# A change to a kernel

A Trainium2 kernel in Tile. Each change is traced through the code before it is run; then its result is given, and at the end why.

## The inputs

From the reference program:

~~~python
D_MODEL = 2048
BATCH = 1
SEQ = 512
DEPTH = 1
DEC_BATCH = 8
DEC_SEQ = 4
PAST_LEN = 1024
PAGE_SIZE = 128
N_BRANCH = 4
BRANCH_W = D_MODEL // N_BRANCH
CHUNK = 128
A_GROUPS = 4
A_GDIM = BRANCH_W // A_GROUPS
CONV_W = 31
H_C = 4
HD = BRANCH_W // H_C
Q_BLOCK = 128
FORGET_BIAS = 3.0
N_MEM = 256
H_M = 4
HD_M = BRANCH_W // H_M
IN_COLS = 12 * BRANCH_W + H_C + N_BRANCH * D_MODEL
ALPHA = (2 * DEPTH) ** 0.25
BETA = (8 * DEPTH) ** -0.25
LN_EPS = 1e-5
kernel_name = 'hybrid_gated_fox_gmlp_conv_step'
_first_inputs = setup_inputs
_narrow_inputs = setup_inputs
~~~

The reference program's inputs, by name, type and shape:

~~~text
x_prompt: float32 [1, 512, 2048]
x_sample: float32 [8, 4, 2048]
mem_prompt: float32 [1, 256, 2048]
cache_k: float32 [1, 80, 128, 4, 128]
cache_v: float32 [1, 80, 128, 4, 128]
cache_logf: float32 [1, 80, 128, 4]
cache_mem_k: float32 [1, 8, 256, 4, 128]
cache_mem_v: float32 [1, 8, 256, 4, 128]
state_conv: float32 [1, 8, 30, 512]
page_table: int32 [8, 8]
w_in: float32 [1, 2048, 14340]
w_mem_k: float32 [1, 2048, 512]
w_mem_v: float32 [1, 2048, 512]
ln_v_g: float32 [1, 512]
ln_v_b: float32 [1, 512]
w_s: float32 [1, 4, 128, 128]
b_s: float32 [1, 4, 128]
w_dw: float32 [1, 31, 512]
b_dw: float32 [1, 512]
ln_c_g: float32 [1, 512]
ln_c_b: float32 [1, 512]
w_pw: float32 [1, 512, 512]
b_pw: float32 [1, 512]
b_f: float32 [1, 4]
w_branch: float32 [1, 4, 512, 2048]
w_out: float32 [1, 2048, 2048]
ln_g: float32 [1, 2048]
ln_b: float32 [1, 2048]
~~~

## The kernel

This version passes the check below. Parts that the changes do not touch are left out, as marked.

~~~python
from contextlib import ExitStack
import concourse.bass as bass
import concourse.tile as tile
from concourse import mybir
from concourse._compat import with_exitstack
F32 = mybir.dt.float32
F32R = mybir.dt.float32r
I32 = mybir.dt.int32
AF = mybir.ActivationFunctionType
ALU = mybir.AluOpType
AX = mybir.AxisListType
D = 2048
BW = 512
KT = D // 128
HALF = 272
# ... lines 16 to 26 left out
class Side:
# ... lines 28 to 31 left out
    def add(self, gen, chain):
        self.q[chain].append(gen)
        return gen
    def vector(self, n):
        for _ in range(n):
            if self.vec and next(self.vec, self) is self:
                self.vec = None
    def later(self, f):
        self.post.append(f)
    def flush(self):
        while self.post:
            self.post.pop(0)()
    def _run(self, c):
        try:
            return next(self.q[c][0])
        except StopIteration:
            self.q[c].pop(0)
    def step(self, n):
        n = list(n)
        for i in range(max(n)):
            for c in range(2):
                if i < n[c] and self.q[c] and self._run(c):
                    n[c] = 0
    def finish(self, *gens):
        for g in gens:
            for c in range(2):
                while g in self.q[c]:
                    self._run(c)
                    self.flush()
class Piece:
    def __init__(self, **kw):
        self.steps = (2, 1)
# ... lines 64 to 69 stand in the diff
    nc = tc.nc
    V, S, G, T, SP = nc.vector, nc.scalar, nc.gpsimd, nc.tensor, nc.sync
    const = ctx.enter_context(tc.tile_pool(name="const", bufs=1))
    big = ctx.enter_context(tc.tile_pool(name="big", bufs=1))
    acc_p = ctx.enter_context(tc.tile_pool(name="acc", bufs=4, space=bass.MemoryType.PSUM))
    dram = ctx.enter_context(tc.tile_pool(name="dram", bufs=1, space=bass.MemoryType.DRAM))
    ps_p = ctx.enter_context(tc.tile_pool(name="ps", bufs=4, space=bass.MemoryType.PSUM))
    cnt = [0]
    def nm(p):
        cnt[0] += 1
        return f"{p}{cnt[0]}"
    def slot(shape, dt=F32, n="slot"):
        return big.tile(shape, dt, tag="slot", bufs=18, name=nm(n))
    def kt_t(shape, dt=F32, n="kt"):
        return big.tile(shape, dt, tag="kt", bufs=3, name=nm(n))
    def s2(shape, dt=F32, n="s2"):
        return big.tile(shape, dt, tag="s2", bufs=5, name=nm(n))
    def st(shape, dt=F32, n="st"):
        return big.tile(shape, dt, tag="st", bufs=8, name=nm(n))
    def ps():
        return ps_p.tile([128, 512], F32, tag="ps", name=nm("ps"))
    def accb():
        return acc_p.tile([128, 512], F32, tag="acc", name=nm("acc"))
# ... lines 93 to 95 left out
    w_branch = I["w_branch"][0]
# ... lines 97 to 105 left out
    side = Side()
# ... lines 107 to 119 left out
    def tri(out, n, sign, op, fill):
        G.affine_select(out=out, in_=out, pattern=[[sign, n]], base=0, channel_multiplier=-sign,
                        compare_op=op, fill=fill)
    def consts_first():
        G.memset(ident, 0.0)
        G.affine_select(out=ident, in_=ident, pattern=[[-1, 128]], base=0, channel_multiplier=1,
                        compare_op=ALU.not_equal, fill=1.0)
    def consts_rest():
        pf = st([128, 1], n="pf")
        G.iota(pf, pattern=[[0, 1]], base=0, channel_multiplier=1, allow_small_or_imprecise_dtypes=True)
        G.dma_start(out=idx, in_=I["page_table"].rearrange("b g -> (b g)").partition_broadcast(128))
        G.memset(eps, EPS)
        V.memset(bf8, 0.0)
        G.dma_start(out=bf8[0:4], in_=I["b_f"].rearrange("o h -> h o"))
        G.memset(blku, 1.0)
        tri(blku, 32, 1, ALU.is_ge, 0.0)
        G.affine_select(out=blku, in_=blku, pattern=[[-4, 8], [0, 4]], base=0, channel_multiplier=1,
                        compare_op=ALU.is_ge, fill=0.0)
        V.tensor_copy(out=expd.rearrange("p (h y) -> p h y", h=4), in_=blku.unsqueeze(1).to_broadcast([32, 4, 32]))
        V.tensor_reduce(out=mhead, in_=ident.rearrange("p (h y) -> p h y", h=4), axis=AX.X, op=ALU.add)
        V.memset(ncr.bitcast(F32), 0.0)
        V.tensor_scalar(out=idx, in0=idx, scalar1=128.0, scalar2=pf, op0=ALU.mult, op1=ALU.add)
# ... lines 142 to 144 left out
    def t_mnew():
        for _ in range(6):
# ... lines 147 to 149 left out
        V.tensor_scalar(out=mnew, in0=b[:, 0:32], scalar1=-1.0, scalar2=-NEG, op0=ALU.add, op1=ALU.mult)
        yield
    def t_cconv():
        w = s2([124, 128], n="wdwr")
        G.dma_start(out=w, in_=I["w_dw"][0].rearrange("j (c p) -> (j c) p", p=128))
        c = s2([16, 128], n="cstr")
        for i, k in enumerate(("b_dw", "ln_c_g", "ln_c_b", "b_pw")):
            G.dma_start(out=c[4 * i:4 * i + 4], in_=I[k].rearrange("o (c p) -> (o c) p", p=128))
        for _ in range(4):
# ... lines 159 to 163 left out
        V.tensor_copy(out=t[:, 0:124], in_=b[:, 0:124])
        V.tensor_copy(out=t[:, 124:140], in_=b[:, 128:144])
# ... lines 166 to 170 left out
    def x_load(kg):
        a = slot([128, 4, 512], n="xr")
        xraw[kg] = a
        if kg:
            SP.dma_start(out=a, in_=xp[:, kg * 512:(kg + 1) * 512].rearrange("(j p) c -> p j c", p=128))
            return
        for p in pieces[0:2]:
            p.raw = big.tile([128, 2, 256], F32, tag="raw", bufs=5, name=nm("raw"))
        for k in range(4):
            SP.dma_start(out=a[:, :, k * 128:(k + 1) * 128],
                         in_=xp[:, k * 128:(k + 1) * 128].rearrange("(j p) c -> p j c", p=128))
            SP.dma_start(out=pieces[k // 2].raw[:, k % 2], in_=w_in[k * 128:(k + 1) * 128, Q_C:Q_C + 256])
    def xs_load(kg):
        xsraw[kg] = kt_t([16, 2, 512], n="xsr")
        SP.dma_start(out=xsraw[kg], in_=xs[:, kg * 512:(kg + 1) * 512].rearrange("(j p) c -> p j c", p=16))
    def split(hi, lo, src):
        S.activation(out=hi, in_=src, func=AF.Copy)
        V.tensor_tensor(out=lo, in0=src, in1=hi.bitcast(F32), op=ALU.subtract)
# ... lines 189 to 191 left out
    def x_make(kg, k):
        a, b = xraw[kg], xsraw[kg]
        if k == 0:
            xhl[kg] = (slot([128, 4, 2, HALF], F32R, n="xh"), slot([128, 4, 2, HALF], F32R, n="xl"))
        h, l = xhl[kg]
        for hf in range(2):
# ... lines 198 to 200 left out
            T.transpose(p[:, 256:272], b[:, hf, k * 128:(k + 1) * 128], ident[0:16, 0:16])
            split(h[:, k, hf, :], l[:, k, hf, :], p[:, 0:HALF])
    pieces = []
    def std_load(p):
        p.raw = big.tile([128, 2, 256], F32, tag="raw", bufs=5, name=nm("raw"))
        SP.dma_start(out=p.raw, in_=p.src.rearrange("(k p) c -> p k c", p=128))
    def std_conv(p):
        p.w = big.tile([128, 2, 2, 256], F32R, tag="whl", bufs=4, name=nm("whl"))
        split_later(p.w[:, 0], p.w[:, 1], p.raw)
    def mm_k(p, mv, c, k):
        if p.first and k == 0:
            p.st[c] = [accb() for _ in p.parts]
        for wp, mp in ((0, 0), (0, 1), (1, 0)):
            for i, (lo, hi) in enumerate(p.parts):
                T.matmul(out=p.st[c][i][:, 0:hi - lo], lhsT=p.w[:, wp, k, c * 128:(c + 1) * 128],
                         rhs=mv[mp][:, p.k0 + k, lo:hi],
                         start=(p.first or (c, i) == p.fresh) and k == 0 and wp == 0 and mp == 0,
                         stop=p.last and k == 1 and wp == 1, skip_group_check=p.fresh is not None)
    def std_mm(p):
        mv = p.mov()
# ... lines 221 to 226 stand in the diff
            for k in range(2):
                mm_k(p, mv, c, k)
            side.flush()
        if p.last:
            p.later = evac_col(p, 0)
    def evac_col(p, c):
        return [p.fn(c, i, p.st[c][i][:, 0:hi - lo]) for i, (lo, hi) in enumerate(p.parts)]
    def std_evac(p):
        for f in p.later + evac_col(p, 1):
            if f:
                f()
    def add_pair(src, movs, fn, done=None, parts=((0, HALF), (HALF, 2 * HALF)), steps=(2, 1), after=None):
        s = {}
        n = 2 * len(movs)
        for g in range(n):
            p = Piece(src=src[g * 256:(g + 1) * 256], mov=movs[g // 2], k0=2 * (g % 2), first=g == 0, last=g == n - 1,
                      st=s, fn=fn, load=std_load, conv=std_conv, mm=std_mm, parts=parts, steps=steps)
            if after and g % 2:
                p.after = after[g // 2]
            if p.last:
                def ev(p=p):
                    std_evac(p)
                    if done:
                        done()
                p.evac = ev
            pieces.append(p)
    sx = {}
    XSEL = {"P1": (0, 0), "P2": (1, 0), "P4": (1, 1)}
    SSEL = {"P5": 0, "P6": 1, "P7": 2, "P3": 3}
    def t_sx(kgs):
        for kg in kgs:
            sx[kg] = (slot([128, 2, 4, HALF], F32R, n="sh"), slot([128, 2, 4, HALF], F32R, n="sl"))
            (h11, h12, h21, h22), (l11, l12, l21, l22) = [
                [t.bitcast(F32).rearrange("p (j k) x t -> p j k x t", k=2)[:, :, k, x] for x in range(2) for k in range(2)]
                for t in xhl[kg]]
            tmp = kt_t([128, 2, 2, HALF], n="sxt")
            t1, t2 = tmp[:, 0], tmp[:, 1]
            for o, a, b, op, i in ((t1, h21, h22, ALU.add, None), (t2, l21, l22, ALU.add, None), (t1, t1, t2, ALU.add, 0),
                                   (t1, t1, h11, ALU.subtract, None), (t1, t1, l11, ALU.subtract, 1),
                                   (t1, h12, t1, ALU.subtract, None), (t1, t1, l12, ALU.add, 3),
                                   (t2, h11, h21, ALU.subtract, None), (t1, l11, l21, ALU.subtract, None),
                                   (t2, t2, t1, ALU.add, 2)):
                side.later(lambda o=o, a=a, b=b, op=op: V.tensor_tensor(out=o, in0=a, in1=b, op=op))
                yield 1
                if i is not None:
                    side.later(lambda o=o, i=i: split(sx[kg][0][:, :, i], sx[kg][1][:, :, i], o))
                    yield 1
    def s_load(p):
        if p.kind == "P1":
            n = 2 * len(p.kgs)
            for k in range(2):
                for c in range(2):
                    t = p.s["B", k, c] = s2([128, n, 128], n="sw")
                    SP.dma_start(out=t, in_=p.src[0:n * 256, c * 128:(c + 1) * 128]
                                 .rearrange("(i k p) c -> k p i c", k=2, p=128)[k])
    def s_conv(p):
        side.flush()
        b = p.s["B", 0, 0], p.s["B", 0, 1], p.s["B", 1, 0], p.s["B", 1, 1]
        src = {"P1": 0, "P5": 0, "P3": 3, "P6": 3, "P7": 1, "P2": 2, "P4": 2}[p.kind]
        p.w = big.tile([128, 2, 2 * len(p.kgs), 128], F32R, tag="whl", bufs=4, name=nm("whl"))
        split_later(p.w[:, 0], p.w[:, 1], b[src])
        def sub(o, x, y):
            side.later(lambda: V.tensor_tensor(out=b[o], in0=b[x], in1=b[y], op=ALU.subtract))
        if p.kind == "P1":
            sub(0, 1, 0)
        elif p.kind == "P5":
            sub(1, 3, 1)
        elif p.kind == "P3":
            sub(3, 3, 0)
        elif p.kind == "P2":
# ... lines 297 to 302 stand in the diff
            p.st[0], p.st[1] = [b_, a], [c_, d]
            s["gs"] = kt_t([128, 2, 2, HALF], n="gs")
        hf, c = {"P2": (0, 0), "P5": (0, 1), "P3": (0, 1)}.get(p.kind, (1, 0))
        acc = p.st[c][hf][:, 0:HALF]
        n = 2 * len(p.kgs)
        for i in range(n):
            kg, j = p.kgs[i // 2], i % 2
            for wp, mp in ((0, 0), (0, 1), (1, 0)):
                if p.kind in XSEL:
                    k, x = XSEL[p.kind]
                    mv = xhl[kg][mp][:, 2 * j + k, x]
                else:
                    mv = sx[kg][mp][:, j, SSEL[p.kind]]
                T.matmul(out=acc, lhsT=p.w[:, wp, i, :], rhs=mv,
                         start=p.kind in ("P1", "P2", "P5") and i == 0 and wp == 0 and mp == 0,
                         stop=i == n - 1 and wp == 1, skip_group_check=True)
        side.flush()
        gs = s["gs"]
        d = {"P1": gs[:, 0, 0, :], "P5": gs[:, 1, 1, :], "P6": gs[:, 1, 0, :]}.get(p.kind)
        if d is not None:
            S.activation(out=d, in_=acc, func=AF.Copy)
        elif p.kind == "P7":
            V.tensor_tensor(out=gs[:, 1, 1, :], in0=gs[:, 1, 1, :], in1=acc, op=ALU.add)
    def add_strassen(src, movs, fn, kgs, after=()):
        st_, s = {}, {}
        kinds = ("P1", "P5", "P6", "P3", "P7", "P2", "P4")
# ... lines 329 to 334 stand in the diff
        for g in rest:
            p = Piece(src=src[g * 256:(g + 1) * 256], mov=movs[g // 2], k0=2 * (g % 2), first=False, last=g == rest[-1],
                      st=st_, fn=lambda c, i, a: fn(c, i, a, s["gs"][:, c, i, :]), load=std_load, conv=std_conv,
                      mm=std_mm, parts=((0, HALF), (HALF, 2 * HALF)), fresh=(1, 1) if g == rest[0] else ())
# ... lines 339 to 345 stand in the diff
    def flat(hl):
        return [t.rearrange("p k x y -> p k (x y)") for t in hl]
    xmov = [lambda kg=kg: flat(xhl[kg]) for kg in range(4)]
    def add_proj(col, fn, done=None, **kw):
        for m in range(2):
            add_pair(w_in[:, col + m * 256:col + (m + 1) * 256], xmov,
                     lambda c, hf, a, m=m: fn(2 * m + c, hf, a), done if m == 1 else None, **kw)
    def tcols(j):
        return j // 2, (j % 2) * 128
    B = {}
    def blk(n):
        B[n] = slot([128, 4, 2, HALF], n=n)
        return B[n]
    def lazy(n):
        return B[n] if n in B else blk(n)
    tasks = {}
    def ev_qc(c, hf, a):
        S.activation(out=lazy("qc")[:, c, hf, :], in_=a, func=AF.Copy, scale=QS)
    def ev_kc(c, hf, a):
        V.tensor_copy(out=lazy("kc")[:, c, hf, :], in_=a)
    def ev_vc(c, hf, a):
        S.activation(out=lazy("vcT")[:, c, hf, :], in_=a, func=AF.Copy)
    def sample(src):
        sm = s2([128, 4, 32], n="sm")
        G.tensor_copy(out=sm.rearrange("p c (x y) -> p c x y", x=2), in_=src[:, :, :, 256:272])
# ... lines 371 to 380 left out
    def t_kout():
        sm = sample(B["kc"])
        for j in range(5):
# ... lines 384 to 388 left out
            SP.dma_start(out=O["ks"] if j == 4 else O["kp"][j * 128:(j + 1) * 128], in_=s[0:n])
            yield
    def t_vtok():
        v = slot([128, 2176], n="vt")
        B["vt"] = v[:, 0:2048].rearrange("p (j c) -> p j c", j=4)
        B["caus"] = v[:, 2048:2176]
        G.memset(B["caus"], 0.0)
        tri(B["caus"], 128, -1, ALU.is_ge, NEG)
        sm = sample(B["vcT"])
        for j in range(5):
# ... lines 399 to 403 left out
            SP.dma_start(out=O["vs"] if j == 4 else O["vp"][j * 128:(j + 1) * 128], in_=d)
            yield
    def f_load(p):
        p.raw = big.tile([128, 16, 4], F32, tag="raw", bufs=5, name=nm("raw"))
        SP.dma_start(out=p.raw, in_=w_in[:, F_C:F_C + 4].rearrange("(k p) c -> p k c", p=128))
# ... lines 409 to 411 left out
    def f_mm(p):
        p.acc = [accb(), accb()]
        for kt in range(KT):
            for mp in range(2):
                for hf in range(2):
                    T.matmul(out=p.acc[hf][0:8, 0:HALF], lhsT=p.w[:, kt, :],
# ... lines 418 to 420 left out
    def f_evac(p):
        zf = kt_t([8, 2, HALF], n="zf")
        for hf in range(2):
            V.tensor_scalar(out=zf[:, hf, :], in0=p.acc[hf][0:8, 0:HALF], scalar1=bf8, scalar2=None, op0=ALU.add)
        tasks["f"] = side.add(t_f(zf), 1)
    def t_f(zf):
        zs = s2([8, 2, 16], n="zs")
        V.tensor_copy(out=zs, in_=zf[:, :, 256:272])
# ... lines 429 to 441 left out
        V.tensor_scalar(out=a, in0=z, scalar1=-1.0, scalar2=None, op0=ALU.mult)
        V.tensor_tensor(out=a, in0=a, in1=z, op=ALU.max)
        S.activation(out=e, in_=a, func=AF.Exp, scale=-1.0)
        V.tensor_scalar(out=u, in0=e, scalar1=1.0, scalar2=None, op0=ALU.add)
        S.activation(out=l, in_=u, func=AF.Ln)
        yield
        V.tensor_scalar(out=m, in0=u, scalar1=1.0, scalar2=None, op0=ALU.is_equal)
        V.tensor_scalar(out=a, in0=u, scalar1=-1.0, scalar2=None, op0=ALU.add)
        V.tensor_tensor(out=a, in0=a, in1=m, op=ALU.add)
        V.reciprocal(out=a, in_=a)
        V.tensor_tensor(out=l, in0=l, in1=a, op=ALU.mult)
        V.tensor_tensor(out=l, in0=l, in1=m, op=ALU.add)
        V.tensor_tensor(out=l, in0=l, in1=e, op=ALU.mult)
        V.tensor_scalar(out=z, in0=z, scalar1=0.0, scalar2=None, op0=ALU.min)
        V.tensor_tensor(out=lf, in0=z, in1=l, op=ALU.subtract)
        SP.dma_start(out=O["lfp"].rearrange("(j p) h -> p j h", p=128), in_=lf[:, 0:4, :])
        SP.dma_start(out=O["lfs"], in_=lf[0:32, 4, :])
        yield
        tt = s2([128, 256], n="tri")
        G.memset(tt, 1.0)
# ... lines 462 to 468 left out
        V.tensor_copy(out=cq.rearrange("p j h -> p (j h)"), in_=b[:, 0:16])
        V.tensor_copy(out=tot.rearrange("p j h -> p (j h)"), in_=b[:, 16:32])
# ... lines 471 to 479 left out
        V.tensor_scalar(out=nt, in0=b[0:4], scalar1=-1.0, scalar2=None, op0=ALU.mult)
        for kh in range(2):
            ni = nt[:, kh * 256:(kh + 1) * 256]
            V.tensor_copy(out=ncr[64 * kh:64 * kh + 4], in_=ni)
            nh = kt_t([4, 256], F32R, n="nh")
# ... lines 485 to 487 left out
    def softmax(P, groups=1):
        nmx = st([128, 2], n="nmx")
        rs = st([128, 2], n="rs")
        V.tensor_reduce(out=nmx[:, 0:groups], in_=P, axis=AX.X, op=ALU.max, negate=True)
        for g in range(groups):
            S.activation(out=P[:, g], in_=P[:, g], func=AF.Exp, bias=nmx[:, g:g + 1], accum_out=rs[:, g:g + 1])
        def scale():
            V.reciprocal(out=rs[:, 0:groups], in_=rs[:, 0:groups])
            for g in range(groups):
                V.tensor_scalar(out=P[:, g], in0=P[:, g], scalar1=rs[:, g:g + 1], scalar2=None, op0=ALU.mult)
        return scale
    def t_attn_c():
        q, k, vt = B["qc"], B["kc"], B["vt"]
# ... lines 501 to 521 left out
        def st_t(h, qt):
            n = (qt + 1) * 128
            P = Ps.pop((h, qt))[0]
# ... lines 525 to 530 left out
        def st_v(h, qt):
            hf, o = tcols(qt)
            PT = PTs.pop((h, qt))
# ... lines 534 to 545 left out
            if 0 <= i - 2 < n:
                st_t(*jobs[i - 2])
                yield
            if i < n:
                st_s(*jobs[i])
                yield
    qscr = {k: dram.tile([32, 512], F32, name="q" + k) for k in ("qc", "qm")}
    S_ = {}
    def t_qtok(k):
        sm = sample(B[k])
        yield
        b = ps()
        tok_major(B[k], 4, b, sm)
        yield
        t = s2([32, 512], n="qt")
        V.tensor_copy(out=t, in_=b[0:32])
        SP.dma_start(out=qscr[k], in_=t)
        if k == "qc":
            side.vec = v_scores()
        yield
# ... lines 566 to 573 stand in the diff
        def load_page(n):
            if n < len(pages):
                k, b, pg, _ = pages[n]
                if k == "qc":
                    gpage(kr[:, n % 2], ck, b, pg)
                else:
                    SP.dma_start(out=kr[:, n % 2], in_=cmk[b, pg * 128:(pg + 1) * 128].rearrange("p h d -> p (h d)"))
        def load_q(i, t):
            if i < len(batches):
                k, b, _ = batches[i]
                r = b * 4 + t
                SP.dma_start(out=qb[:, t], in_=qscr[k][r:r + 1].rearrange("o c -> (o c)").partition_broadcast(128))
        load_page(0)
        for t in range(4):
            load_q(0, t)
        for _ in range(24):
            yield
        for n, (k, b, pg, i) in enumerate(pages):
            if k == "qm" and k not in S_:
                S_[k] = s2([128, 256], n="Lm")
            for t in range(4):
                for h in range(4):
                    o = pg * 128 + h * 32 + b * 4 + t
                    junk = S_["junk"] if "junk" in S_ else S_.setdefault("junk", ct([128, 128], n="junk"))
                    V.tensor_tensor_reduce(out=junk, in0=kr[:, n % 2, h * 128:(h + 1) * 128],
                                           in1=qb[:, t, h * 128:(h + 1) * 128], op0=ALU.mult, op1=ALU.add, scale=1.0,
                                           scalar=0.0, accum_out=S_[k][:, o:o + 1])
# ... lines 601 to 607 left out
            if pg == batches[i][2] - 1:
                done[k] += 1
                if done[k] == 8:
                    tasks["d" + k] = side.add(t_decode(k), 0)
    def t_new():
        while any(tasks["f"] in c for c in side.q):
            yield
        L = S_["qc"]
        prep = kt_t([128, 1088], n="prep")
# ... lines 617 to 619 left out
        V.tensor_tensor(out=t4, in0=b[:, 0:4], in1=mhead, op=ALU.mult)
        V.tensor_reduce(out=cqr, in_=t4, axis=AX.X, op=ALU.add)
        nl = prep[0:32, 0:128]
        V.tensor_scalar(out=nl.rearrange("p (h y) -> p h y", h=4),
                        in0=lf[0:32, 4, :].unsqueeze(2).to_broadcast([32, 4, 32]), scalar1=-1.0, scalar2=None,
                        op0=ALU.mult)
        qn = prep[:, 128:256].rearrange("p (h y) -> p h y", h=4)
        kn = prep[:, 256:384].rearrange("p (h y) -> p h y", h=4)
        for d, sr in ((qn, B["qc"]), (kn, B["kc"])):
# ... lines 629 to 634 left out
        V.scalar_tensor_tensor(out=L[:, NPG * 128:NPG * 128 + 32], in0=b[:, 0:32], scalar=cqr, in1=mnew, op0=ALU.add,
                               op1=ALU.add)
        yield
    def t_bias():
        L = S_["qc"]
        idxl = st([64, 1], I32, n="idxl")
        G.dma_start(out=idxl, in_=I["page_table"].rearrange("b (g o) -> (b g) o", o=1))
        gl = s2([64, 512], n="gl")
        G.indirect_dma_start(out=gl, out_offset=None, in_=clf,
                             in_offset=bass.IndirectOffsetOnAxis(ap=idxl[:, 0:1], axis=0))
        prep = kt_t([128, 1088], n="prep")
        ts = prep[:, 0:256]
        G.memset(ts, 1.0)
        tri(ts[:, 0:128], 128, -1, ALU.is_gt, 0.0)
        for _ in range(3):
# ... lines 650 to 654 left out
        V.tensor_copy(out=lp, in_=b[:, 0:256])
# ... lines 656 to 663 left out
        lv = L[:, 0:NPG * 128].rearrange("p (g y t) -> p g y t", g=NPG, t=4)
        V.tensor_tensor(out=lv, in0=lv,
                        in1=b[:, 0:256].rearrange("p (y g) -> p g y", g=NPG).unsqueeze(3).to_broadcast([128, NPG, 32, 4]),
                        op=ALU.add)
        yield 1
    def t_decode(k):
        q, L = B[k], S_[k]
        fox = k == "qc"
# ... lines 672 to 676 left out
        for kc in range(npg // pc):
            b = ps()
            for pg in range(pc):
                o = (kc * pc + pg) * 128
                T.transpose(b[:, pg * 128:(pg + 1) * 128], L[:, o:o + 128], ident)
            d = L[:, kc * pc * 128:(kc + 1) * pc * 128]
# ... lines 683 to 687 left out
        scale = softmax(L.rearrange("p (g n) -> p g n", g=1))
# ... lines 689 to 693 left out
        def load_v(i):
            if i < len(vo):
                g, pg = vo[i]
                vl[i] = slot([128, 4, 512], n="vr")
# ... lines 698 to 700 left out
                else:
                    SP.dma_start(out=vl[i], in_=cmv[4 * g:4 * g + 4, pg * 128:(pg + 1) * 128]
# ... lines 703 to 705 left out
        PT = (slot if fox else s2)([128, npg, 8, 32], n="PTs")
        G.memset(PT[:, :, :, 16:32], 0.0)
        for kc in range(npg // pc):
            b = ps()
            for pg in range(pc):
                o = (kc * pc + pg) * 128
                T.transpose(b[:, pg * 128:(pg + 1) * 128], L[:, o:o + 128], ident)
# ... lines 713 to 720 left out
        if fox:
            b = ps()
            T.transpose(b[0:32, 0:128], L[:, npg * 128:npg * 128 + 32], ident)
            PnT = s2([64, 8, 32], n="PnT")[32:64]
            G.memset(PnT[:, :, 16:32], 0.0)
# ... lines 726 to 735 left out
        for i, (g, pg) in enumerate(vo):
            if pg == 0:
                ob = ps()
            vr = vl.pop(i)
# ... lines 740 to 752 left out
            for _ in range(2):
# ... lines 754 to 756 left out
    def gpage(dst, src, b, pg):
        j = b * NPG + pg
        G.indirect_dma_start(out=dst, out_offset=None, in_=src,
# ... lines 760 to 763 left out
    def m_load(p):
        p.raw = big.tile([128, 512], F32, tag="raw", bufs=5, name=nm("raw"))
        SP.dma_start(out=p.raw, in_=p.src)
        if p.wi == 0 and p.kt % 2 == 0:
            if p.kt == 0:
                mem["ring"] = slot([128, 4, 2, 256], n="mr")
            t = mem["ring"][:, p.kt // 2 % 4]
            SP.dma_start(out=t, in_=memp[:, p.kt * 128:(p.kt + 2) * 128].rearrange("(j p) c -> p j c", p=128))
            mem["r"] = t
    def m_conv(p):
        p.w = big.tile([128, 2, 512], F32R, tag="whl", bufs=4, name=nm("whl"))
        split_later(p.w[:, 0], p.w[:, 1], p.raw)
        if p.wi == 0 and p.kt % 2 == 0:
            t = mem["ring"][:, p.kt // 2 % 4]
# ... lines 778 to 781 left out
            if p.kt == 0:
                mem["T"] = slot([128, 2, 2, 512], F32R, n="mT")
            m = mem["T"][:, p.kt // 2 % 2]
            split_later(m[:, 0], m[:, 1], b)
    def m_mm(p):
        side.step(p.steps if p.wi == 0 else (0, 0))
# ... lines 788 to 797 left out
    def m_evac(p):
        if p.wi == 0:
            B["mkv"] = slot([128, 2048], n="mkv")
            mem["k"] = [s2([128, 512], n="mk") for _ in range(2)]
            for j in range(2):
                S.activation(out=mem["k"][j], in_=mem["a", 0, j], func=AF.Copy)
                SP.dma_start(out=O["mkp"][j * 128:(j + 1) * 128], in_=mem["k"][j])
        else:
            for j in range(2):
                d = B["mkv"][:, 1024 + j * 512:1024 + (j + 1) * 512]
                V.tensor_copy(out=d, in_=mem["a", 1, j])
                SP.dma_start(out=O["mvp"][j * 128:(j + 1) * 128], in_=d)
# ... lines 810 to 815 left out
            tasks["am"] = side.add(t_attn_m(), 1)
    def t_attn_m():
# ... lines 818 to 828 left out
        def st_t(h, hf):
            P = Ps.pop((h, hf))[0]
# ... lines 831 to 838 left out
        def st_v(h, hf):
            PT = PTs.pop((h, hf))
# ... lines 841 to 853 left out
                st_t(*jobs[i - 2])
                yield
            if i < n:
                st_s(*jobs[i])
                yield
    def ev_gate(n, br, wait=()):
        tmp = {}
        def fn(c, hf, a):
            if br not in B:
                side.finish(*[tasks[t] for t in wait])
                B[br] = (slot([128, 4, 2, HALF], F32R, n="bh"), slot([128, 4, 2, HALF], F32R, n="bl"))
            if c % 2 == 0 and hf == 0:
                tmp[0] = kt_t([128, 2, 2, HALF], n="sg")
            sg = tmp[0][:, c % 2, hf, :]
            S.activation(out=sg, in_=a, func=AF.Sigmoid)
            V.tensor_tensor(out=sg, in0=a, in1=sg, op=ALU.mult)
            def rest():
                V.tensor_tensor(out=sg, in0=sg, in1=B[n][:, c, hf, :], op=ALU.mult)
                split(B[br][0][:, c, hf, :], B[br][1][:, c, hf, :], sg)
# ... lines 873 to 885 stand in the diff
                if not sgs:
                    sgs["gs"] = kt_t([128, 2, 2, HALF], n="gs")
# ... lines 888 to 909 stand in the diff
        S.activation(out=lazy("ua")[:, c, hf, :], in_=a, func=AF.Gelu_apprx_tanh)
    def t_a():
        cA = slot([128, 2176], n="cA")
        wsT = cA[:, 0:512]
        bsb = cA[:, 512:1024].rearrange("p (g t) -> p g t", g=4)
        lng, lnb = cA[:, 1024:1536], cA[:, 1536:2048]
        wsS = cA[0:32, 2048:2176].rearrange("p (g b t) -> p g b t", g=4, b=8)
        SP.dma_start(out=cA[:, 512:1024], in_=I["b_s"].rearrange("o g t -> (o g t)").partition_broadcast(128))
        SP.dma_start(out=lng, in_=I["ln_v_g"][0].partition_broadcast(128))
        SP.dma_start(out=lnb, in_=I["ln_v_b"][0].partition_broadcast(128))
        va = slot([128, 2176], n="vta")
        vt = va[:, 0:2048].rearrange("p (j c) -> p j c", j=4)
        stats = va[:, 2048:2088]
        vs = kt_t([32, 512], n="vsa")
        stt = stats[:, 0:30].rearrange("p (j s) -> p j s", j=5)
        mv = stats[:, 30:40].rearrange("p (j s) -> p j s", j=5)
        V.memset(mv, 1.0)
        rep = va[:, 2088:2120]
        V.tensor_copy(out=rep.rearrange("p (b t) -> p b t", b=8), in_=ident[:, 0:4].unsqueeze(1).to_broadcast([128, 8, 4]))
# ... lines 929 to 938 left out
        SP.dma_start(out=wr, in_=I["w_s"][0].rearrange("g t s -> t g s"))
        G.affine_select(out=wr, in_=wr, pattern=[[0, 4], [-1, 128]], base=0, channel_multiplier=1,
# ... lines 941 to 943 left out
        V.reciprocal(out=rstd, in_=rstd)
        yield
        for j in (4, 0, 1, 2, 3):
            n = 32 if j == 4 else 128
            d = vs if j == 4 else vt[:, j]
            V.scalar_tensor_tensor(out=d, in0=d, scalar=mv[0:n, j, 0:1], in1=lng[0:n], op0=ALU.subtract, op1=ALU.mult)
            V.scalar_tensor_tensor(out=d, in0=d, scalar=rstd[0:n, j:j + 1], in1=lnb[0:n], op0=ALU.mult, op1=ALU.add)
            if j == 4:
                SP.dma_start(out=O["chv"], in_=vs)
# ... lines 953 to 956 left out
        V.tensor_copy(out=wsT, in_=b)
# ... lines 958 to 963 left out
        V.tensor_copy(out=w4, in_=b[0:32, 0:16].rearrange("p (g t) -> p g t", g=4))
        for g in range(4):
            V.tensor_tensor(out=wsS[:, g], in0=w4[:, g].unsqueeze(1).to_broadcast([32, 8, 4]),
                            in1=blku.rearrange("p (b t) -> p b t", b=8), op=ALU.mult)
        yield
        while "ua_done" not in B:
            yield
        u = B["ua"]
        for j in range(4):
# ... lines 973 to 979 left out
            G.tensor_tensor(out=u[:, :, hf, o:o + 128], in0=t, in1=u[:, :, hf, o:o + 128], op=ALU.mult)
# ... lines 981 to 986 left out
        V.tensor_tensor(out=t, in0=b[:, 0:128].rearrange("p (g b t) -> p g b t", g=4, b=8),
                        in1=bsb[:, :, 0:4].unsqueeze(2).to_broadcast([128, 4, 8, 4]), op=ALU.add)
        uv = u[:, :, :, 256:272]
        V.tensor_tensor(out=uv, in0=t.rearrange("p g (x b) t -> p g x (b t)", x=2), in1=uv, op=ALU.mult)
# ... lines 991 to 993 left out
    def ev_bb(c, hf, a):
        if "hb" not in B:
            B["hb"] = slot([128, 4, 542], n="hb")
            V.memset(B["hb"][:, :, 0:30], 0.0)
            B["hs"] = kt_t([128, 4, 8, 34], n="hs")
        sg = s2([128, HALF], n="sb")
        S.activation(out=sg, in_=a, func=AF.Sigmoid)
        ab = B["ab"][:, c, hf, :]
        V.tensor_tensor(out=B["hb"][:, c, 30 + hf * 256:30 + (hf + 1) * 256], in0=ab[:, 0:256], in1=sg[:, 0:256],
                        op=ALU.mult)
        V.tensor_tensor(out=B["hs"][:, c, 4 * hf:4 * hf + 4, 30:34],
                        in0=ab[:, 256:272].rearrange("p (b t) -> p b t", b=4),
                        in1=sg[:, 256:272].rearrange("p (b t) -> p b t", b=4), op=ALU.mult)
    def t_b():
# ... lines 1008 to 1010 left out
        rr = [s2([120, 512], n="scr") for _ in range(2)]
        for g in range(2):
            SP.dma_start(out=rr[g], in_=sc[g * 120:(g + 1) * 120])
# ... lines 1014 to 1029 left out
        SP.dma_start(out=O["cvp"], in_=o)
        yield
        for g in range(2):
# ... lines 1033 to 1039 left out
            SP.dma_start(out=O["cvs"].rearrange("b i c -> (b i) c")[g * 120:(g + 1) * 120], in_=o)
            yield
        y = blk("yb")
        ys = s2([128, 4, 8, 4], n="ys")
        for t in range(4):
            tmp = kt_t([128, 4, 8, 31], n="cvt")
            V.tensor_tensor(out=tmp, in0=hs[:, :, :, t:t + 31],
                            in1=wdw.rearrange("p j c -> p c j").unsqueeze(2).to_broadcast([128, 4, 8, 31]), op=ALU.mult)
            V.tensor_reduce(out=ys[:, :, :, t], in_=tmp, axis=AX.X, op=ALU.add)
            yield
        for c in range(4):
            V.tensor_scalar(out=y[:, c, :, 256:272], in0=ys[:, c].rearrange("p (x b) t -> p x (b t)", x=2),
                            scalar1=cst[:, c:c + 1], scalar2=None, op0=ALU.add)
        yield
        for c in range(4):
            yv = y[:, c, :, 0:256]
            for j in range(31):
                hv = hb[:, c, j:j + 512].rearrange("p (x t) -> p x t", x=2)
                if j == 0:
                    V.tensor_scalar(out=yv, in0=hv, scalar1=wdw[:, 0, c:c + 1], scalar2=cst[:, c:c + 1], op0=ALU.mult,
                                    op1=ALU.add)
# ... lines 1061 to 1069 stand in the diff
            b = ps()
            for c in range(4):
                T.matmul(out=b[32 * c:32 * c + 32, 0:HALF], lhsT=jn[:, 0:32], rhs=src(c), start=True, stop=True)
            t = s2([128, HALF], n="jt")
            S.activation(out=t, in_=b[:, 0:HALF], func=AF.Copy)
            yield
            b = ps()
            T.matmul(out=b[:, 0:HALF], lhsT=jn, rhs=t, start=True, stop=True)
            return b
        rs = []
        for hf in range(2):
            yv = y[:, :, hf, :]
            b = yield from mean(lambda c: y[:, c, hf, :])
            V.tensor_tensor(out=yv, in0=yv, in1=b[:, 0:HALF].unsqueeze(1).to_broadcast([128, 4, HALF]),
                            op=ALU.subtract)
            sq = kt_t([128, 4, HALF], n="sq")
            S.activation(out=sq, in_=yv, func=AF.Square)
            yield
            b = yield from mean(lambda c: sq[:, c, :])
            r = s2([128, HALF], n="rs")
            S.activation(out=r, in_=b[:, 0:HALF], func=AF.Sqrt, bias=eps)
            V.reciprocal(out=r, in_=r)
            rs.append(r)
            yield
        B["yhl"] = (slot([128, 4, 2, HALF], F32R, n="yh"), slot([128, 4, 2, HALF], F32R, n="yl"))
        for hf in range(2):
            yv = y[:, :, hf, :]
            G.tensor_tensor(out=yv, in0=yv, in1=rs[hf].unsqueeze(1).to_broadcast([128, 4, HALF]), op=ALU.mult)
            sg = [None] * 4
            for c in range(5):
                if c < 4:
                    sg[c] = s2([128, HALF], n="ysg")
                    S.activation(out=sg[c], in_=y[:, c, hf, :], func=AF.Sigmoid, scale=cst[:, 4 + c:5 + c],
                                 bias=cst[:, 8 + c:9 + c])
                if c:
                    z = y[:, c - 1, hf, :]
                    V.tensor_scalar(out=z, in0=z, scalar1=cst[:, 3 + c:4 + c], scalar2=cst[:, 7 + c:8 + c], op0=ALU.mult,
                                    op1=ALU.add)
                    V.tensor_tensor(out=z, in0=z, in1=sg[c - 1], op=ALU.mult)
                    split_later(B["yhl"][0][:, c - 1, hf, :], B["yhl"][1][:, c - 1, hf, :], z)
                yield
    def ev_gb(c, hf, a):
        sg = s2([128, HALF], n="sg")
        S.activation(out=sg, in_=a, func=AF.Sigmoid)
        V.tensor_tensor(out=lazy("gb")[:, c, hf, :], in0=a, in1=sg, op=ALU.mult)
    def ev_pw(c, hf, a):
        if "brB" not in B:
            B["brB"] = (slot([128, 4, 2, HALF], F32R, n="bh"), slot([128, 4, 2, HALF], F32R, n="bl"))
        o = s2([128, HALF], n="pw")
        V.scalar_tensor_tensor(out=o, in0=a, scalar=B["cst"][:, 12 + c:13 + c], in1=B["gb"][:, c, hf, :], op0=ALU.add,
                               op1=ALU.mult)
        return lambda: split(B["brB"][0][:, c, hf, :], B["brB"][1][:, c, hf, :], o)
    hhl = [None] * 4
    def h_split(i):
        def go():
            hhl[i] = (slot([128, 4, 544], F32R, n="hh"), slot([128, 4, 544], F32R, n="hl"))
            for lo, n, hf, o in ((0, HALF, 0, 0), (HALF, 16, 1, 256), (288, 256, 1, 0)):
                split(hhl[i][0][:, :, lo:lo + n], hhl[i][1][:, :, lo:lo + n], hacc[i][:, :, hf, o:o + n])
        return go
    hmov = [lambda i=i: hhl[i] for i in range(4)]
    fin = {}
    def fin_x(g, j):
        def go():
            t = fin["x", g, j] = slot([128, D], n="xa")
            if j == 2:
                SP.dma_start(out=t[0:32], in_=xs)
            else:
                SP.dma_start(out=t, in_=xp[(2 * g + j) * 128:(2 * g + j + 1) * 128])
            if "st" not in fin:
                fin["st"] = slot([128, 3, 8, 6], n="fst")
        return go
    def fin_p(k):
        def go():
            fin[k] = slot([128, D], n=k)
            SP.dma_start(out=fin[k], in_=I[k][0].partition_broadcast(128))
        return go
    def ev_out(c, _, a):
        if c == 0:
            fin["y"] = kt_t([128, 2, 288], n="yT")
# ... lines 1149 to 1153 left out
    def t_out(m, y):
        yield 1
        for j in range(3):
# ... lines 1157 to 1161 left out
            V.scalar_tensor_tensor(out=x, in0=x, scalar=ALPHA, in1=b[0:n, 0:256], op0=ALU.mult, op1=ALU.add)
# ... lines 1163 to 1166 left out
    def t_ln(tiles, rest=0):
# ... lines 1168 to 1182 left out
        for g, j in tiles:
            n, mv, r = par[g, j]
            x = fin["x", g, j]
            for q in range(4):
                w = slice(q * 512, (q + 1) * 512)
                xq, lg, lb = x[0:n, w], fin["ln_g"][0:n, w], fin["ln_b"][0:n, w]
                V.scalar_tensor_tensor(out=xq, in0=xq, scalar=mv[0:n, 0:1], in1=lg, op0=ALU.subtract, op1=ALU.mult)
                V.scalar_tensor_tensor(out=xq, in0=xq, scalar=r[0:n], in1=lb, op0=ALU.mult, op1=ALU.add)
                d = O["ys"][:, w] if j == 2 else O["yp"][(2 * g + j) * 128:(2 * g + j + 1) * 128, w]
                (SP if rest or q % 2 == 0 else S).dma_start(out=d, in_=xq)
                for _ in range(rest):
# ... lines 1194 to 1196 left out
    def o_load(p):
        p.raw = big.tile([128, 512], F32, tag="raw", bufs=5, name=nm("raw"))
        SP.dma_start(out=p.raw, in_=w_out[p.kt * 128:(p.kt + 1) * 128, p.nb * 512:(p.nb + 1) * 512])
    def o_conv(p):
        if p.nb < 3 or p.kt < LATE or p.kt >= 12:
            p.w = big.tile([128, 2, 512], F32R, tag="whl", bufs=4, name=nm("whl"))
        else:
            if p.kt % 2 == 0:
                oacc["w"] = slot([128, 2, 2, 512], F32R, n="wo")
# ... lines 1206 to 1214 left out
    def o_evac(nb, j):
        x = fin["x", 1, j][:, nb * 512:(nb + 1) * 512]
        V.scalar_tensor_tensor(out=x, in0=x, scalar=ALPHA, in1=oacc[nb, j], op0=ALU.mult, op1=ALU.add)
        V.bn_stats(out=fin["st"][:, j, nb], in_=x)
    held = []
    def o_mm(p):
# ... lines 1221 to 1224 left out
        else:
            held.append(p)
        side.flush()
    def o_last(p):
# ... lines 1229 to 1236 left out
        for _ in ln:
            pass
        o_evac(3, 1)
        for _ in t_ln(((1, 1),)):
            pass
    def qc_done():
        side.add(t_qtok("qc"), 1)
    def kc_done():
        tasks["ko"] = side.add(t_kout(), 1)
        side.add(t_new(), 1)
    def vc_done():
        tasks["vt"] = side.add(t_vtok(), 1)
        tasks["ac"] = side.add(t_attn_c(), 1)
    def qm_done():
        side.add(t_qtok("qm"), 0)
    add_proj(Q_C, ev_qc, qc_done)
    fp = Piece(load=f_load, conv=f_conv, mm=f_mm, last=True)
    fp.evac = lambda: f_evac(fp)
    pieces.append(fp)
    add_proj(K_C, ev_kc, kc_done)
    add_proj(V_C, ev_vc, vc_done)
    add_proj(Q_M, ev_qm, qm_done)
    for kt in range(KT):
        for wi, w in enumerate(("w_mem_k", "w_mem_v")):
            p = Piece(load=m_load, conv=m_conv, mm=m_mm, wi=wi, kt=kt, last=kt == KT - 1, src=I[w][0][kt * 128:(kt + 1) * 128])
            if kt == KT - 1:
# ... lines 1263 to 1288 stand in the diff
    for nb in range(4):
        for kt in range(KT):
            p = Piece(load=o_load, conv=o_conv, mm=o_mm, nb=nb, kt=kt, last=kt == KT - 1)
            if p.last:
# ... lines 1293 to 1304 stand in the diff
        marks["out"] + 6: fin_x(0, 2),
        marks["out"] + 16: fin_p("ln_g"),
        marks["out"] + 24: fin_p("ln_b"),
        marks["out"] + 44: fin_x(1, 0),
        marks["out"] + 52: fin_x(1, 1),
    }
    with tc.manual_schedule():
        n = len(pieces)
        for i, p in enumerate(pieces):
            p.i = i
        nload, nconv = 0, 0
        def load():
            nonlocal nload
            pieces[nload].load(pieces[nload])
            nload += 1
        def conv():
            nonlocal nconv
            pieces[nconv].conv(pieces[nconv])
            nconv += 1
            while nload < min(nconv + 4, n):
# ... lines 1325 to 1335 left out
        for p in pieces[0:2]:
            p.w = big.tile([128, 2, 2, 256], F32R, tag="whl", bufs=4, name=nm("whl"))
        def first(k):
            p = pieces[k // 2]
            split(p.w[:, 0, k % 2], p.w[:, 1, k % 2], p.raw[:, k % 2])
        x_make(0, 0)
        first(0)
        x_load(3)
        for j, (i, k) in enumerate(seq):
            if j + 1 < len(seq):
                x_make((j + 1) // 4, (j + 1) % 4)
            if j < 3:
                first(j + 1)
            if k == 1:
                conv()
            for c in range(2):
                mm_k(pieces[i], pieces[i].mov(), c, k)
            side.flush()
            if j == 15:
                consts_rest()
            if j == 3:
                xs_load(3)
        pieces[7].later = evac_col(pieces[7], 0)
        tasks["mn"] = side.add(t_mnew(), 1)
        for i in range(8, n):
            p = pieces[i]
            if i and pieces[i - 1].evac:
                pieces[i - 1].evac()
            if i in at:
# ... lines 1365 to 1371 stand in the diff
        side.finish(*side.q[0])
        side.finish(*[g for q in side.q for g in list(q)])
_INS = ["x_prompt", "x_sample", "mem_prompt", "cache_k", "cache_v", "cache_logf", "cache_mem_k", "cache_mem_v",
        "state_conv", "page_table", "w_in", "w_mem_k", "w_mem_v", "ln_v_g", "ln_v_b", "w_s", "b_s", "w_dw", "b_dw",
        "ln_c_g", "ln_c_b", "w_pw", "b_pw", "b_f", "w_branch", "w_out", "ln_g", "ln_b"]
_OUTS = [(1, 512, 2048), (8, 4, 2048),
         (1, 1, 512, 4, 128), (1, 1, 512, 4, 128), (1, 1, 512, 4), (1, 1, 30, 512),
         (1, 1, 256, 4, 128), (1, 1, 256, 4, 128),
         (1, 8, 4, 4, 128), (1, 8, 4, 4, 128), (1, 8, 4, 4), (1, 8, 30, 512), (1, 8, 4, 512)]
def kernel(**inputs):
    import numpy as _np
    import concourse.bacc as _bacc
    import concourse.tile as _tile
    from concourse import mybir as _mybir
    from concourse.bass_utils import run_bass_kernel_spmd as _run
    nc = _bacc.Bacc("TRN2", target_bir_lowering=False, num_devices=1)
    arrays, ins, outs = {}, {}, []
    for name in _INS:
        a = _np.ascontiguousarray(inputs[name])
        arrays[f"in_{name}_dram"] = a
        ins[name] = nc.dram_tensor(f"in_{name}_dram", a.shape, _mybir.dt.from_np(a.dtype), kind="ExternalInput").ap()
    for i, shape in enumerate(_OUTS):
        outs.append(nc.dram_tensor(f"out_{i}_dram", shape, _mybir.dt.float32, kind="ExternalOutput").ap())
# ... lines 1395 to 1413 left out
~~~

## The check

Each version is built for the chip and then run in the instruction-level simulator with its race detector on. The run must end, and the outputs must be finite and agree with the reference within bounds. A version can fail by a data race, a semaphore race, a deadlock, NaN or inf, wrong values, a read of memory that it has not written, or a refusal by the build. The simulator fills memory that was never written with NaN and refuses most reads of bytes that still belong to an earlier tile. Tile gives a tile its slot at its first write; tiles of one tag take their slots in the order in which the code first writes them, while other ready work may be reordered; a deadlock over slots is found when the kernel is built.

## Change 1, to the kernel above

~~~diff
--- before.py
+++ after.py
@@ -64,6 +64,7 @@
         self.after = None
         self.evac = None
         self.fresh = None
+        self.pre = None
         self.__dict__.update(kw)
 @with_exitstack
 def hybrid_step(ctx: ExitStack, tc: tile.TileContext, I, O):
@@ -221,6 +222,8 @@
         n = p.steps
         if marks["dw"] <= p.i < marks["pw"] and pieces[p.i - 1].last:
             n = (n[0], 0)
+        elif marks["dw"] <= p.i < marks["pw"]:
+            n = (n[0], 2)
         side.step(n)
         side.vector(rate(p.i))
         for c in range(2):
@@ -297,6 +300,7 @@
             sub(2, 2, 3)
     def s_mm(p):
         side.step(p.steps)
+        side.vector(1)
         s = p.s
         if p.kind == "P1":
             a, b_, c_, d = [accb() for _ in range(4)]
@@ -329,6 +333,8 @@
         order = ("P1", "P5", "P3", "P6", "P7", "P2", "P4")
         new = [Piece(src=src, kgs=kgs, kind=k, s=s, st=st_, load=s_load, conv=s_conv, mm=s_mm, steps=(1, 1), last=False,
                      whole=len(kgs) == len(movs)) for k in order]
+        for p in new[1::2]:
+            p.steps = (1, 0)
         for p, k in zip(new, kinds):
             p.mm = lambda _, q=[n for n in new if n.kind == k][0]: s_mm(q)
         rest = [g for g in range(2 * len(movs)) if g // 2 not in kgs]
@@ -339,7 +345,7 @@
             if p.last:
                 p.evac = lambda p=p: std_evac(p)
             new.append(p)
-        for p, f in zip(new[6:], after):
+        for p, f in zip(new[6:], after or ()):
             p.after = f
         pieces.extend(new)
         return s
@@ -566,8 +572,9 @@
     def v_scores():
         batches = [("qc", b, NPG) for b in range(3)] + [("qm", b, 2) for b in range(8)] + \
                   [("qc", b, NPG) for b in range(3, 8)]
-        S_["qc"] = kt_t([128, 1056], n="L")
-        kr = kt_t([128, 2, 512], n="kr")
+        lk = slot([128, 2176], n="lk")
+        S_["qc"] = lk[:, 0:1056]
+        kr = lk[:, 1056:2080].rearrange("p (j c) -> p j c", j=2)
         qb = slot([128, 4, 512], n="qb")
         pages = [(k, b, pg, i) for i, (k, b, n) in enumerate(batches) for pg in range(n)]
         done = {"qc": 0, "qm": 0}
@@ -873,13 +880,27 @@
             return rest
         return fn
     hacc = [None] * 4
+    hscr = [dram.tile([128, 2, 2, HALF], F32, name=f"h{m}") for m in range(8)]
+    behind = []
     def ev_str(c, hf, a, gs):
         if (c, hf) != (0, 1):
             V.tensor_tensor(out=gs, in0=gs, in1=a, op=ALU.add)
             a = gs
         S.activation(out=gs, in_=a, func=AF.Sigmoid)
-    def add_gates(i, br, first, afters=None, strassen=()):
-        sgof = {}
+    def add_gates(i, br, place, afters=None, strassen=()):
+        sgof, hof, ring = {}, {}, {}
+        def h_load(m):
+            if place == 1:
+                if m == 0:
+                    ring[0] = slot([128, 2, 2, 2, HALF], n="hr")
+                hof[m] = ring[0][:, m % 2]
+            else:
+                if m % 2 == 0:
+                    hacc[m // 2] = slot([128, 4, 2, HALF], n="h")
+                hof[m] = hacc[m // 2][:, 2 * (m % 2):2 * (m % 2) + 2]
+            SP.dma_start(out=hof[m], in_=hscr[m])
+        def h_store(m):
+            behind.append((3, lambda: SP.dma_start(out=hscr[m], in_=hof[m])))
         for m in range(8):
             sgof[m] = {}
             def ev_sig(c, hf, a, sgs=sgof[m]):
@@ -888,22 +909,23 @@
                 S.activation(out=sgs["gs"][:, c, hf, :], in_=a, func=AF.Sigmoid)
             def ev_prod(c, hf, a, m=m):
                 gs = sgof[m]["gs"]
-                mt = 2 * m + c
-                if hacc[mt // 4] is None:
-                    hacc[mt // 4] = slot([128, 4, 2, HALF], n="h")
-                hd = hacc[mt // 4][:, mt % 4, hf, :]
                 s = gs[:, c, hf, :]
-                if first:
-                    V.tensor_tensor(out=hd, in0=a, in1=s, op=ALU.mult)
+                V.tensor_tensor(out=s, in0=a, in1=s, op=ALU.mult)
+                if place:
+                    hd = hof[m][:, c, hf, :]
+                    G.tensor_tensor(out=hd, in0=hd, in1=s, op=ALU.add)
                 else:
-                    V.tensor_tensor(out=s, in0=a, in1=s, op=ALU.mult)
-                    G.tensor_tensor(out=hd, in0=hd, in1=s, op=ALU.add)
+                    hof[m] = gs
             col = GATE + i * D + m * 256
+            k = len(pieces)
             if m in strassen:
                 sgof[m] = add_strassen(w_in[:, col:col + 256], xmov, ev_str, (0, 1), afters if m == 7 else ())
             else:
                 add_pair(w_in[:, col:col + 256], xmov, ev_sig, after=afters if m == 7 else None)
-            add_pair(w_branch[i, :, m * 256:(m + 1) * 256], [lambda: flat(B[br])], ev_prod)
+            if place:
+                pieces[k].pre = lambda m=m: h_load(m)
+            add_pair(w_branch[i, :, m * 256:(m + 1) * 256], [lambda: flat(B[br])], ev_prod,
+                     (lambda m=m: h_store(m)) if place < 2 else None)
     def ev_va(c, hf, a):
         S.activation(out=lazy("va")[:, c, hf, :], in_=a, func=AF.Gelu_apprx_tanh)
     def ev_ua(c, hf, a):
@@ -1061,9 +1083,10 @@
                 else:
                     V.scalar_tensor_tensor(out=yv, in0=hv, scalar=wdw[:, j, c:c + 1], in1=yv, op0=ALU.mult,
                                            op1=ALU.add)
-                if j % 2:
-                    yield
+                yield
         del B["hb"], B["hs"]
+        while "gb_on" not in B:
+            yield 1
         jn = s2([128, 128], n="jn")
         V.memset(jn, 1.0 / 128)
         def mean(src):
@@ -1263,26 +1286,28 @@
                 p.evac = lambda p=p: m_evac(p)
             pieces.append(p)
     marks = {}
+    STR = {3: range(8), 2: range(1, 7), 1: range(8)}
     add_proj(V_A, ev_va, lambda: tasks.__setitem__("a", side.add(t_a(), 0)))
     add_proj(U_A, ev_ua, lambda: B.__setitem__("ua_done", 1))
     add_proj(G_A, ev_gate("ua", "brA", ("a",)))
     marks["gates"] = len(pieces)
-    add_gates(0, "brA", True)
+    add_gates(0, "brA", 0)
     add_proj(G_M, ev_gate("qm", "brM", ("am", "dqm")))
-    add_gates(3, "brM", False)
+    marks["gm"] = len(pieces)
+    add_gates(3, "brM", 1, strassen=STR[3])
     marks["conv"] = len(pieces)
     add_proj(A_B, ev_ab)
     add_proj(B_B, ev_bb, lambda: tasks.__setitem__("b", side.add(t_b(), 1)))
     marks["dw"] = len(pieces) + 8
     add_proj(G_C, ev_gate("qc", "brC", ("ac", "dqc")))
-    add_gates(2, "brC", False)
+    add_gates(2, "brC", 1, strassen=STR[2])
+    marks["gb"] = len(pieces)
     add_proj(G_B, ev_gb)
     marks["pw"] = len(pieces)
     for m in range(2):
         add_pair(I["w_pw"][0][:, m * 256:(m + 1) * 256], [lambda: flat(B["yhl"])],
                  lambda c, hf, a, m=m: ev_pw(2 * m + c, hf, a))
-    marks["last"] = len(pieces)
-    add_gates(1, "brB", False, [h_split(0), h_split(1), h_split(2)], range(2, 8))
+    add_gates(1, "brB", 2, [h_split(0), h_split(1), h_split(2)], STR[1])
     marks["out"] = len(pieces)
     for m in range(8):
         add_pair(w_out[:, m * 256:(m + 1) * 256], hmov, ev_out, done_out(m), parts=((0, 288),), steps=(1, 1))
@@ -1293,12 +1318,13 @@
                 p.evac = lambda p=p: o_last(p)
             pieces.append(p)
     def rate(i):
-        return 4 if i < marks["gates"] else 5
+        return 4 if marks["gm"] <= i < marks["conv"] and STR[3] else 5
     at = {
         marks["conv"]: lambda: side.add(t_cconv(), 1),
         marks["pw"]: lambda: side.finish(tasks["b"]),
-        marks["last"]: lambda: tasks.__setitem__("sx", [side.add(t_sx((g,)), 1 - g) for g in (0, 1)]),
-        marks["last"] + 20: lambda: side.finish(*tasks["sx"]),
+        marks["gates"] + 55: lambda: tasks.__setitem__("sx", side.add(t_sx((0, 1)), 0)),
+        marks["gm"]: lambda: side.finish(tasks["sx"]),
+        marks["gb"]: lambda: B.__setitem__("gb_on", 1),
         marks["out"] + 1: h_split(3),
         marks["out"] + 3: fin_x(0, 0),
         marks["out"] + 4: fin_x(0, 1),
@@ -1365,7 +1391,15 @@
                 at[i]()
             while nconv <= min(i + 3, n - 1):
                 conv()
+            if p.pre:
+                p.pre()
             p.mm(p)
+            for _ in range(len(behind)):
+                n_, f = behind.pop(0)
+                if n_:
+                    behind.append((n_ - 1, f))
+                else:
+                    f()
             if p.after:
                 p.after()
         pieces[-1].evac()
~~~

### Trace

1. The hunks in order.
- `Piece` gains `pre`.
- `std_mm` takes 2 steps of chain 1 in `dw..pw`.
- `s_mm` gains `side.vector(1)`, and odd Strassen pieces get steps (1,0).
- `after or ()` admits None.
- `L` and `kr` leave tag kt (3 slots) for one slot-tag tile `lk`.
- `hscr` adds eight DRAM tiles, with `behind` as a delay list.
- `add_gates` spills sums to DRAM (place 0), uses a two-half ring `hr` (place 1) or `hacc` (place 2).
- `t_b` yields at every tap and waits for `gb_on`.
- `STR` sets Strassen use in branches 3, 2 and 1.
- `rate` and `at` change, and the main loop runs `pre` and `behind`.

2. Piece numbers. A projection is 16 pieces and the mem part 32. Q, f, K, V, Q_M, mem, V_A, U_A and G_A end at 144, so `gates` = 145. Place 0 costs 8 × (8+2) = 80, to 224. G_M is 225 to 240 and `gm` = 241. A Strassen column block has 7+4+2 = 13 pieces, so branch 3 is 241 to 344 and `conv` = 345. `dw` = 385 and G_C ends at 392. Branch 2 is 2×10+6×13 = 98, to 490. `gb` = 491, `pw` = 507, branch 1 is 511 to 614, `out` = 615.

3. `lk`: the tile has 2176 columns. L takes 0:1056, which is NPG·128+32 with NPG = 8. kr takes 1056:2080, that is 2×512. The views are disjoint and inside the tile. L's users slice and rearrange it, which an access pattern allows. Closed.

4. Spill order. Is `hscr[m]` written before it is read? For m=0 of place 0, `ev_prod` sets `hof[m] = gs`. The evacuation runs at the start of the next piece, and `done` appends `(3, ...)`. The loop `behind.append((n_ - 1, f))` counts 3, 2, 1, 0, so the store is emitted three iterations after that one. The m=7 store falls near piece 228. Branch 3's load of m=0 is at 241, and its m=7 load is later. Branch 3's last store is near 348 and branch 2's first load is at 393. Branch 2's last is near 494 and branch 1 starts at 511. Every store precedes its load in code, and the tile framework adds the wait for DRAM tiles, as it does for `qscr`. The Trainium skill's DMA page says that one queue does not order a dependent DMA, so that semaphore is what counts. Closed.

5. Lambdas. `m=m` is bound in `pre`, in `done` and in `ev_prod`. `place`, `hof` and `ring` are per call. `hof[m]` is per m, so a delayed store reads the right view.

6. Does the ring half get overwritten early? h_load(2) uses half 0 again, at the first piece of m=2. Store 0 is emitted three pieces after the first piece of m=1, and m=1 has at least 10 pieces. The load is later in code and waits for the store. `[128,2,2,HALF]` matches `hscr` in shape. The G add has SBUF operands only, `hd` and `s`. Both are legal on GPSIMD.

7. Do the DRAM tiles share one slot? The pool has bufs=1. `qscr` keeps `qqc` live past the write of `qqm`, since batches 3 to 7 of qc come after qm, and that version passes. Distinct names therefore get distinct storage, and h0 to h7 do too.

8. The sum. Branch 0 writes product to `s` and stores it; branches 3 and 2 add and store; branch 1 adds into `hacc[m // 2]`. Block m covers rows 2m and 2m+1, so `2 * (m % 2)` puts rows 2m, 2m+1 in `hacc[(2m)//4]`, as before. `h_split(3)` at `out`+1 follows the last product. Closed.

9. Strassen sums exist in time? `t_sx` is queued at 200 on chain 0, and `side.finish(tasks["sx"])` runs at 241 before `p.mm`. `s_conv` only reads weights, so the earliest sx read is P5 at 242. Its closure reads `kg` late, but each `yield 1` ends the chain's turn and a flush follows, so `kg` has not moved. Closed.

10. Slot tag, 18 buffers. Around 200 the long-lived tiles are xhl 8, sx 4, qc, qb, lk, qm and brA 2: 18 exactly if `mkv` is free. The dqm task is ahead of t_sx on chain 0 if scores reach 40 pages by then. At 233 brM replaces brA, still 18. At 241 qm is last read by the evacuation before `p.pre`, so `hr` takes its place: 18.

11. Does decode of qc then find slots? It needs `PT` and at least one `vr`. `qb` is free once the scores end. With 16 score steps a page (yields are in lines left out), 24+1280 = 1304 steps are needed from about piece 19. At 5 a piece to 240 that gives about 1110 if the memory pieces also step, which is left out. Branch 3 gives 6·4+7 = 31 per block, so the scores would end near 322. The live set then is xhl 8, sx 4, qc, lk, brM 2, hr = 17, one free. The decode's transposes and waits come before `vr` and `PT`; near 345 to 348 brM and hr go, which leaves 4. This is close, and its exact spacing stands in lines left out. If the memory pieces do not step, the scores end near 366 and there is room. No cycle is shown.

12. Later peaks. Branch 2: xhl 8, sx 4, brC 2, hr, hb, yb = 17. G_B: xhl 8, sx 4, yb, yhl 2, gb, and hr until its store = 17. `pw` adds brB 2, with yb and hr done: 8+4+2+1+2 = 17. Branch 1: 8+4+2+4 = 18 at m=6. The splits start after P4's piece, when sx and xhl 0 and 1 (8 slots) are last read, and three pairs need 6. Closed.

13. s2, five buffers: Strassen weights hold four at once. In branch 2 `STR[2]` omits m=0 and m=7, so rr and ys of `t_b` have pieces 377 to 402 to pass, and `jn` comes only after `gb_on`, when the weights are gone. In branch 3 qm's tasks were finished at G_M. qc's decode takes `PnT`, which fits as the fifth, but a second s2 tile of that decode alongside would not; its position again depends on the lines left out.

14. kt, three buffers: L and kr gave up two. A place-0 `gs` lives until its store, while the next `gs` is first written about eight pieces on. One is free for `t_sx`. Room is better than before.

15. Loops in `t_b`: `while "gb_on" not in B: yield 1` could spin in `finish` only before 491; the finish of `b` is at 507. `dqc` must exist at 384: even the lower step count, about 950+248+200, exceeds 1304. `done` for qm comes well before 233. `range(2, 8)` to `range(8)` in branch 1 and `after or ()` are consistent.

16. Weighing: data flow through `hscr`, the ring and `sx` is ordered and correct. The remaining risk is a slot cycle while qc is decoded with branch 3 open, where counts come to exactly 17 or 18. The riskiest new access is the `h_load` reading `hscr[m]`; it closes because each store precedes the next branch's load in code, in spite of the countdown of 3 in `behind`, and the tile framework adds the wait. The counts meet 18 at several points without exceeding it. The forecast is a pass, with deadlock the main alternative.

Verdict before the run: it passes the check (chance of passing: 66 in 100).

### Result

The version deadlocked.

~~~text
DeadlockException: Deadlock detected!
Tile pw1772_17654 (needed by I-17655, InstTensorScalarPtr from kernel.py::1142) is waiting for a slot of tag 's2' of pool 'big' (bufs=5); all of that tag's slots are held by pw1771_17652, sw1753_17492, sw1754_17494, sw1755_17496, sw1756_17498.
Tile acc1777_17671 (needed by I-17673, InstMatmult from kernel.py::216) is waiting for a slot of tag 'acc' of pool 'acc' (bufs=4); all of that tag's slots are held by acc1765_17594, acc1766_17608, acc1767_17609, acc1776_17670.
If the tiles on a line above must be live at the same time, raise bufs= for their tag or give some of them another tag.
  line 1444, in kernel: with _tile.TileContext(nc) as tc:
~~~

## Trying a fix

The message's first line has `pw1772` waiting for an `s2` slot; `pw1771` and four Strassen weights `sw1753` to `sw1756` hold all five. `evac_col` makes two `pw` tiles per column, and `std_evac` runs their splits only after column 1 added two more, so a pair needs four. Loads likely run seven pieces ahead: P1 at 511 is loaded about 504, before the `w_pw` pieces 507 to 510. Its weights leave only through later `s_conv` work behind the waiting matmuls; the `acc` line follows. `strassen` changing from `range(2, 8)` to `STR[1]`, a `range(8)`, set it off. A repair must keep Strassen loads behind the last `ev_pw`; one plain block does so, while a fresh tag would cost space. `STR[2]` already spares its ends, and branch 3 follows G_M, whose evacuation takes no `s2`.

~~~diff
--- before.py
+++ after.py
@@ -1287,5 +1287,5 @@
             pieces.append(p)
     marks = {}
-    STR = {3: range(8), 2: range(1, 7), 1: range(8)}
+    STR = {3: range(8), 2: range(1, 7), 1: range(1, 8)}
     add_proj(V_A, ev_va, lambda: tasks.__setitem__("a", side.add(t_a(), 0)))
     add_proj(U_A, ev_ua, lambda: B.__setitem__("ua_done", 1))
~~~

Block 0 of branch 1 becomes ten plain pieces, 511 to 520, so P1 stands at 521 and is loaded near 514. The last `w_pw` evacuation is emitted at 511, so four `pw` tiles meet no `sw` tile. `out` moves to 612; slot-tag counts stay at most 18. The build had scheduled the earlier branches, so their slot risks are largely spent. A deadlock in the `hacc` and `h_split` stretch, or a race hidden so far, remains possible. Chance of passing: 82 in 100.

The patched version passed the check.

The run confirms that keeping block 0 of branch 1 plain clears the deadlock and that no second fault stood behind it for this check; the patched version was not run on a chip. The patch cures the fault and adds no waits of its own. It gives up one of the eight Strassen blocks that the change gave branch 1. The prefetch distance, marked likely, rests on a loop whose body is left out; the message itself shows that the four weights held their slots before `pw1772` could take one. The try's "A repair must keep Strassen loads behind the last `ev_pw`" is stronger than the fault requires: what has to go is the meeting of four `sw` tiles with `pw` tiles whose splits wait for later `pw` writes, and moving the loads is one way to remove it.

## Why change 1 failed

The five `s2` buffers bound tiles from first write to last read, in the order in which the code writes them. A tile whose release has to wait, directly or through other slots, for the write that needs its slot can never make room. The rule comes from the check's description and `bufs=5` in `s2`. Before the change, `range(2, 8)` left two ordinary blocks between the `w_pw` pieces and branch 1's first Strassen piece, so its load too came after the last `ev_pw`.

On a chip. The build stops while the instructions are being ordered, so no program exists and nothing reaches a chip.

The trace in hindsight. Step 13 is the miss. It says "s2, five buffers: Strassen weights hold four at once" and then checks only branches 2 and 3. It never counts the `w_pw` pieces 507 to 510 beside branch 1's weights, though step 2 had placed branch 1 at 511. It also took the weights to be live only from their own piece: "pieces 377 to 402" ignores the loads that run ahead, by which branch 2's first weights, for piece 403, load at about 396.

Step 15 passed `range(2, 8)` to `range(8)` as consistent, without asking what the skipped blocks protected. Step 16 placed the deadlock risk in the slot tag around qc's decode; that did not occur here, and the patched version keeps those lines.

To carry over. When a change moves a multi-tile prefetch earlier or removes ordinary pieces in front of it, count its tag from the iteration that issues the load, together with every tile of that tag that is still live then or is written before the prefetched tiles are last read.
